# A change to a kernel

A Trainium2 kernel in raw Bass. Each change is traced through the code before it is run; then its result is given, and at the end why.

## The inputs

From the reference program:

~~~python
D_MODEL = 1024
BATCH = 1
SEQ = 256
DEPTH = 2
CHUNK = 64
MEM_LEN = 256
N_MIXERS = 2
N_A = (DEPTH + 1) // 2
N_B = DEPTH // 2
D_LRU = D_MODEL // 2
LRU_BLOCKS = 8
LRU_BLK = D_LRU // LRU_BLOCKS
CONV_WIDTH = 4
LRU_C = 8.0
FOX_HEADS = 8
FOX_HD = 64
FOX_WIDTH = FOX_HEADS * FOX_HD
Q_BLOCK = 128
XA_HEADS = 4
XA_HD = 128
XA_WIDTH = XA_HEADS * XA_HD
D_FF = 4 * D_MODEL
EPS = 1e-6
NEG_INF = -1e30
HG_HEADS = 4
HG_DIM = 128
HG_WIDTH = HG_HEADS * HG_DIM
HG_CHUNK = 64
NSA_HEADS = 8
NSA_KV_HEADS = 2
NSA_GROUP = NSA_HEADS // NSA_KV_HEADS
NSA_DIM = 64
NSA_WIDTH = NSA_HEADS * NSA_DIM
NSA_KV_WIDTH = NSA_KV_HEADS * NSA_DIM
CMP_LEN = 32
CMP_STRIDE = 16
CMP_HIDDEN = 256
SLC_LEN = 64
SLC_TOP = 16
SLC_QBLOCK = 32
WINDOW = 512
SWA_QBLOCK = 128
N_BRANCH = 3
MIX_WIDTH = HG_WIDTH + NSA_WIDTH
D_FF_2 = ((8 * D_MODEL + 3 * 256 - 1) // (3 * 256)) * 256
ROPE_THETA = 10000.0
RMS_EPS = 1e-6
NEG = -1e30
FORCED_SCORE = 1e9
IN_WIDTH = sum(IN_SPLITS)
_drawn_inputs = setup_inputs
def setup_inputs(seed=0):
    out = dict(first_inputs(seed))
    for name, value in second_inputs(seed + 1).items():
        if name != "x":
            out[name + "_2"] = value
    return out
def setup_inputs(seed=0):
    import zlib
    import numpy as np
    out = dict(_drawn_inputs(seed))
    spreads = {}
    factors = {'norm_mem': 7.459,
     'xa_q_gain': 8.0,
     'xa_k_gain': 8.0,
     'b_rgate': 31.944,
     'b_igate': 26.403,
     'fox_q_gain': 8.0,
     'fox_k_gain': 8.0,
     'hg_lb_logits_2': 28.389,
     'hg_gnorm_2': 12.535,
     'q_gain_2': 8.0,
     'k_gain_2': 8.0,
     'cmp_pe_k_2': 8.0,
     'cmp_pe_v_2': 12.547,
     'b_forget': 30.8,
     'norm_ffn_2': 6.295}
    for name, (base, spread) in spreads.items():
        noise = np.random.default_rng([zlib.crc32(name.encode()), seed]).standard_normal(out[name].shape)
        drawn = base * np.exp(spread * noise) if base else spread * noise
        out[name] = __import__('jax').numpy.asarray(drawn.astype(out[name].dtype))
    for name, factor in factors.items():
        out[name] = (out[name] * factor).astype(out[name].dtype)
    return out
~~~

## The kernel

This version passes the check below. Parts that the changes do not touch are left out, as marked.

~~~python
from contextlib import ExitStack
import concourse.bass as bass
import numpy as np
from concourse import mybir
ACT = mybir.ActivationFunctionType
ALU = mybir.AluOpType
AX = mybir.AxisListType
F32 = mybir.dt.float32
F32R = mybir.dt.float32r
U32 = mybir.dt.uint32
P = 128
T = 256
TT = T // P
D = 1024
KT = D // P
# ... lines 16 to 20 left out
NSPLIT = 5
AHEAD = NSPLIT - 1
# ... lines 23 to 62 left out
class Fill:
    def __init__(self, bank, turn):
        self.bank, self.turn, self.pos, self.need = bank, turn, None, None
def program(nc, a):
    ctx = ExitStack()
    with ctx:
# ... lines 69 to 73 left out
        xn = sb("xn", [P, TT, D])
        XT2 = sb("XT2", [P, KT, 2, T], F32R)
        XT = (XT2[:, :, 0, :], XT2[:, :, 1, :])
# ... lines 77 to 121 left out
        turn_hi = sem("turn_hi")
        events = {}
        def ev(name):
            if name not in events:
                events[name] = sem("ev_" + name)
            return events[name]
# ... lines 128 to 146 left out
        fills = {}
# ... lines 148 to 151 left out
        state = {"pos": 0, "used": 0}
# ... lines 153 to 168 left out
        xflat = xn[:, :, :].rearrange("p t d -> p (t d)")
# ... lines 170 to 181 left out
        def _(pe):
# ... lines 183 to 187 left out
            def close(name, ins):
                f = fills[name]
                ins.then_inc(bank_full[f.bank], 1)
                f.pos = state["used"] + 1 if state["pos"] else 1 - AHEAD
                f.need = state["pos"]
            def read_out(name):
                pe.wait_ge(bank_free[fills[name].bank], fills[name].turn)
            def unit(src, nk, pooled=False):
                g = state["pos"]
                units.append(src)
                state["pos"] = g + 1
# ... lines 199 to 205 left out
                hi = whi[:, g % NSPLIT, 0:nk * w].rearrange("p (k n) -> p k n", k=nk)
                lo = wlo[:, g % NSPLIT, 0:nk * w].rearrange("p (k n) -> p k n", k=nk)
                return g, hi, lo, w
            def products(out, xh, xl, wh, wl, first, last, begun=None):
                m = pe.matmul(out, xh, wh, start=first, stop=False)
# ... lines 211 to 215 left out
            def tok(pair):
                return lambda k, tt: (pair[0][:, k, tt * P:(tt + 1) * P], pair[1][:, k, tt * P:(tt + 1) * P])
            def linear(names, banks, srcs, nk, lhs, k0=0, kn=None, opened=True, closed=True, behind=None):
                kn = len(srcs) * nk if kn is None else kn
                outs = [PS[fills[n].bank] if not opened else fill(n, b) for n, b in zip(names, banks)]
                for i, src in enumerate(srcs):
                    g, hi, lo, w = unit(src, nk)
                    for j in range(nk):
                        k = k0 + i * nk + j
                        for tt, name in enumerate(names):
# ... lines 226 to 228 left out
                            m = products(outs[tt][:, 0:w], xh, xl, hi[:, j], lo[:, j],
# ... lines 230 to 234 left out
            def by_feature(names, banks, srcs, wide, behind=None):
                outs = [fill(n, b) for n, b in zip(names, banks)]
                at = lambda f: slice(f * P, (f + 1) * P)
                for i, src in enumerate(srcs):
                    g, hi, lo, w = unit(src, 2)
                    for j in range(2):
# ... lines 241 to 243 left out
                        if not wide:
                            for f, name in enumerate(names):
                                m = products(outs[f][:, 0:T], hi[:, j, at(f)], lo[:, j, at(f)], XT[0][:, k, :],
                                             XT[1][:, k, :], k == 0, k == KT - 1, begun if f == 0 else None)
# ... lines 248 to 250 left out
                        if k == KT - 1:
                            for f in range(len(names)):
                                pe.matmul(outs[f][:, 0:T], lo[:, j, at(f)], XT[0][:, k, :], start=False, stop=False)
                        for f, name in enumerate(names):
                            m = pe.matmul(outs[f][:, :], hi[:, j, at(f)], both, start=(k == 0), stop=(k == KT - 1))
# ... lines 256 to 260 left out
                        if k < KT - 1:
                            for f in range(len(names)):
                                pe.matmul(outs[f][:, 0:T], lo[:, j, at(f)], XT[0][:, k, :], start=False, stop=False)
                    if behind and i in behind:
                        behind[i]()
            def by_token(groups, between, after=False):
                held = []
                for tt in range(TT):
                    n = 0
                    for names, banks, srcs, nk, lhs, opened, closed in groups:
                        kn = len(srcs) * nk
                        for i, src in enumerate(srcs):
# ... lines 273 to 276 left out
                            g, hi, lo, w = held[n]
                            if i == 0 and opened:
                                fill(names[tt], banks[tt])
                            for j in range(nk):
# ... lines 281 to 284 left out
                                m = products(PS[fills[names[tt]].bank][:, 0:w], xh, xl, hi[:, j], lo[:, j],
# ... lines 286 to 289 left out
            def by_tile(names, banks, srcs, lhs):
                outs = [fill(n, b) for n, b in zip(names, banks)]
                for i, src in enumerate(srcs):
                    g, hi, lo, w = unit(src, 2)
                    for j in range(2):
                        k = 2 * i + j
                        for tt, name in enumerate(names):
                            xh, xl = lhs(k, tt)
                            m = products(outs[tt][:, 0:w], xh, xl, hi[:, j], lo[:, j], k == 0, k == KT - 1,
# ... lines 299 to 302 left out
            def forget_gates():
                g, hi, lo, _ = unit(a["w_f"][0], KT)
                out = fill("f", 4)
                for k in range(KT):
                    m = products(out[0:8, 0:T], hi[:, k], lo[:, k], XT[0][:, k, :], XT[1][:, k, :], k == 0, k == KT - 1,
                                 1 if k == 0 else None)
                close("f", m)
            def windows_by_unit(kv, flat):
                name = f"ch{L}.{kv}"
                out = fill(name, 3 * kv)
                for u in range(4):
                    g, hi, lo, w = unit(a[f"w_w{L}"][4 * kv + u], 4)
                    for j in range(4):
                        at = kv * 1024 + (4 * u + j) * 32
                        m = products(out[:, 0:w], flat[0][:, at:at + P], flat[1][:, at:at + P], hi[:, j], lo[:, j],
                                     u + j == 0, u + j == 6, 1 if j == 0 else None)
                        if u + j == 6:
                            close(name, m)
                    yield
            def feature_pairs(name, banks, srcs, behind):
                outs = [fill(f"{name}.{f}", b) for f, b in enumerate(banks)]
                for i, src in enumerate(srcs):
                    g, hi, lo, w = unit(src, 2)
                    for j in range(2):
                        k = 2 * i + j
                        for f in range(4):
                            at = slice(f * P, (f + 1) * P)
                            m = products(outs[f // 2][:, (f % 2) * T:(f % 2 + 1) * T], hi[:, j, at], lo[:, j, at],
                                         XT[0][:, k, :], XT[1][:, k, :], k == 0 and f % 2 == 0,
                                         k == KT - 1 and f % 2 == 1, 1 if j == 0 and f == 0 and g else None)
                            if k == KT - 1 and f % 2 == 1:
                                close(f"{name}.{f // 2}", m)
                    if i in behind:
                        behind[i]()
            def block_by_token(name, w, j, lhs, banks, between, after=False, ahead=()):
                by_token([([f"{name}.0", f"{name}.1"], banks, [a[w][4 * j + u] for u in range(4)], 2, lhs, True, True),
                          *ahead], between, after)
            def turn(name, bank, tiles):
                out = fill(name, bank)
                at = 0
                for t in tiles:
                    p, f = t.shape
# ... lines 345 to 354 stand in the diff
            def after_norm(k):
                read_out(f"n{k}.0.0")
                return {(0, 2): lambda: read_out(f"n{k}.0.1"), (0, 3): lambda: turn_norm(k, 1),
                        (1, 0): lambda: read_out(f"n{k}.1.0"), (1, 2): lambda: read_out(f"n{k}.1.1")}
            def out_rows(tag, tt, lo, bank=6):
                turn(f"{tag}.{tt}", bank + tt, [xn[:, tt, lo + j * P:lo + (j + 1) * P] for j in range(4)])
            def attend(tags, specs, between, turn_banks=(6, 7), weave=None, first=None):
                steps = steps_of(tags)
                def scores(n):
                    tag, i, tt, h0, nh, klen, _ = steps[n]
                    hd, kd, qT, kT, V, obank = specs[tag]
                    causal = ATTENTION[tag][1]
                    out = fill(f"{tag}.s{i}", 4 + n % 2)
                    for j in range(nh):
                        m = pe.matmul(out[:, j * klen:(j + 1) * klen], qT(h0 + j)[0:kd, tt * P:(tt + 1) * P],
                                      kT(h0 + j)[0:kd, 0:klen], start=(j == 0 or not causal), stop=not causal)
                    if causal:
                        last = out[:, :].rearrange("p (h k) -> p h k", h=nh)[:, :, klen - P:klen]
                        m = pe.matmul(last, identr, bc(maskr, 1, nh), start=False, stop=True)
                    close(f"{tag}.s{i}", m)
                def turns(n):
                    tag, i = steps[n][0:2]
                    read_out(f"{tag}.s{i}")
                    turn(f"{tag}.t{i}", turn_banks[n % 2], [probs(tag, n)[:, j * P:(j + 1) * P] for j in range(4)])
                def values(n):
                    tag, i, tt, h0, nh, klen, _ = steps[n]
                    hd, kd, qT, kT, V, obank = specs[tag]
                    if h0 == 0:
                        fill(f"{tag}.o{tt}", obank[tt])
                    out = PS[obank[tt]]
                    read_out(f"{tag}.t{i}")
# ... lines 386 to 395 left out
                if first:
                    first()
# ... lines 398 to 417 left out
            def mem_kv(i, tag, banks=(2, 3), behind=None):
                b = a[f"w_kv{i}"]
                j = 0 if tag == "mk" else 1
                linear([f"{tag}{i}.0", f"{tag}{i}.1"], banks, [b[4 * j + u] for u in range(4)], 2, tok(MX),
# ... lines 422 to 424 left out
            def mem_queries(i, tokens=range(TT)):
                for tt in tokens:
                    read_out(f"xq{i}.{tt}")
                    turn(f"xqT{i}.{tt}", 6 + tt,
                         [slot(MEM[i]["xq"], 1024)[:, tt * BLK + h * P:tt * BLK + (h + 1) * P] for h in range(4)])
            def mem_keys(i):
                if i == 0:
                    for tt in range(TT):
                        read_out(f"mk0.{tt}")
# ... lines 434 to 438 left out
            def mem_ready(i, upto=3):
                for n in ("xqT", "mkT", "mv")[0:upto]:
                    for tt in range(TT):
                        read_out(f"{n}{i}.{tt}")
# ... lines 443 to 446 left out
            def out_first(L, w, rows=MX):
                for nb, banks in enumerate(((0, 1), (4, 5))):
                    names = [f"out{L}.{nb}.{tt}" for tt in range(TT)]
                    for u in range(2):
                        linear(names, banks, [a[w][4 * nb + u]], 2, tok(rows), 2 * u, KT, opened=(u == 0))
                        yield
            def out_second(L, w, k, rows):
                for tt in range(TT):
                    read_out(f"{rows}.{tt}")
                late = lambda t, tt: tok(MX)(t + 4, tt)
                by_token([([f"out{L}.{nb}.{tt}" for tt in range(TT)], None, [a[w][4 * nb + 2 + u] for u in range(2)], 2, late,
                           False, True) for nb in range(2)], {(1, 3): lambda: turn_norm(k, 0)})
# ... lines 459 to 466 left out
            def mlp(L, w_in, w_out, blocks, kts, squared, k, first=(4, 5)):
                n = kts // 2
                final = blocks - 1
                def inner(j):
                    if j == 0:
                        block_by_token(f"h{L}.0", w_in, 0, tok(XT), list(first), after_norm(k), True)
# ... lines 473 to 476 left out
                def hidden_ready(j):
                    if j == 0:
                        for tt in range(TT):
                            read_out(f"ht{L}.0.{tt}")
                    else:
                        pe.wait_ge(ev("hid"), state["hid"] + j)
                def outer_part(j, nb):
                    pair = tuple(h[:, j % 2] for h in HT)
                    return ([f"y{L}.{nb}.0", f"y{L}.{nb}.1"], [2 * nb, 2 * nb + 1],
                            [a[w_out][(2 * j + nb) * n + u] for u in range(n)], 2, tok(pair), j == 0, j == final)
                def outer(j):
                    hidden_ready(j)
                    for nb in range(2):
                        names, banks, srcs, nk, lhs, opened, closed = outer_part(j, nb)
                        linear(names, banks, srcs, nk, lhs, 0, kts, opened=opened, closed=closed)
                def turned_hidden(tt):
                    if squared:
                        pe.wait_ge(ev("act"), state["act"] + tt + 1)
                    else:
                        read_out(f"h{L}.0.{tt}")
                    turn(f"ht{L}.0.{tt}", 4 + tt, [hrow[:, tt, i * P:(i + 1) * P] for i in range(kts)])
                next_norm = {(1, 3): lambda: turn_norm(k + 1, 0)} if k + 1 < 10 else {}
                for j in range(blocks):
                    inner(j)
                    if j > 0 and (squared or j < final):
                        outer(j - 1)
                if squared:
                    hidden_ready(final)
                    by_token([outer_part(final, nb) for nb in range(2)], next_norm)
                    state["act"] += TT
                else:
                    hidden_ready(final - 1)
                    by_token([outer_part(j, nb) for j in (final - 1, final) for nb in range(2)],
                             {(0, 2): lambda: hidden_ready(final), **next_norm})
                state["hid"] += final
            state["act"] = state["hid"] = 0
# ... lines 513 to 520 stand in the diff
                normed(1, tt)
            pe.wait_ge(ev("params"), 16 * 3)
            pe.wait_ge(ev("conv"), 1)
            for g, banks in ((0, (2, 3)), (1, (6, 7))):
                for half in range(2):
                    out = fill(f"rg{g}.{half}", banks[half])
                    for j in range(2):
                        f = 2 * half + j
                        m = pe.matmul(out[:, j * T:(j + 1) * T], slot(8, 1024)[:, (4 * g + f) * P:(4 * g + f + 1) * P],
                                      slot(0, 1024)[:, f * T:(f + 1) * T], start=True, stop=True)
                    close(f"rg{g}.{half}", m)
            mem_kv(0, "mk", [0, 1])
            mem_kv(0, "mv", [2, 3], {2: lambda: mem_keys(0)})
            mem_ready(0, 2)
            out_left = out_first(0, "w_o0", tuple(h[:, 0] for h in HT))
            def mem_rows(i, tt):
                read_out(f"ma{i}.o{tt}")
                out_rows(f"mo{i}", tt, 512)
            attend(["ma0"], {"ma0": mem_spec(0)}, {1: lambda: mem_ready(0), (2, 2): lambda: (pe.wait_ge(ev("ylo"), 1), next(out_left)),
                                                   (3, 2): lambda: next(out_left)})
            for tt in range(TT):
                mem_rows(0, tt)
                next(out_left)
            for _ in out_left:
                pass
            out_second(0, "w_o0", 2, "mo0")
            mlp(0, "w_m0", "w_n0", MLP_BLOCKS, 4, True, 2)
            block_by_token("q", "w_b", 0, tok(XT), [0, 1], after_norm(3), True,
                           [(["k.0", "k.1"], [2, 3], [a["w_b"][4]], 2, tok(XT), True, False)])
            def gates_turned():
                read_out("f")
                turn("fz", 5, [slot(6, T)[0:8, tt * P:(tt + 1) * P] for tt in range(TT)])
            forget_gates()
            linear(["k.0", "k.1"], [2, 3], [a["w_b"][5 + u] for u in range(3)], 2, tok(XT), 2, KT, opened=False,
                   behind={0: lambda: (gates_turned(), turn_norm(4, 0)), 1: lambda: turn_norm(4, 1)})
# ... lines 556 to 565 left out
            def heads_turned(n, s, tt):
                pe.wait_ge(ev(("qaug", "kaug")[n == "fk"]), 1)
                if n == "fk":
                    read_out("c")
# ... lines 570 to 572 left out
            block_of("v", "w_b", 2, tok(XT), [2, 3], {2: lambda: heads_turned("fq", 4, 0), 3: lambda: heads_turned("fq", 4, 1)})
            block_of("xq1", "w_b", 3, tok(XT), [0, 1], {0: lambda: heads_turned("fk", 7, 0), 1: lambda: heads_turned("fk", 7, 1)})
            for n in ("fq", "fk"):
                for tt in range(TT):
                    for half in range(2):
                        read_out(f"{n}T.{tt}.{half}")
            for tt in range(TT):
                read_out(f"v.{tt}")
            pe.wait_ge(ev("masked"), 1)
            values_left = by_tile(["mv1.0", "mv1.1"], (2, 3), [a["w_kv1"][4 + u] for u in range(4)], tok(MX))
# ... lines 583 to 586 left out
            def fox_rows():
                for tt in range(TT):
                    read_out(f"fa.o{tt}")
                    out_rows("fo", tt, 0, 0)
            def fox_out():
                for tt in range(TT):
                    read_out(f"fo.{tt}")
                next(out_left)
            attend(["fa", "ma1"], {
# ... lines 596 to 598 left out
                "ma1": mem_spec(1)}, {3: lambda: mem_queries(1), 4: lambda: mem_keys(1), 5: lambda: mem_ready(1, 2),
                                      7: lambda: mem_ready(1), (8, 1): fox_rows, (9, 2): fox_out,
                                      10: lambda: (mem_rows(1, 0), next(out_left))},
                   weave=values_tile, first=lambda: next(values_left))
# ... lines 603 to 609 left out
            for L in (2, 3):
# ... lines 611 to 613 left out
                def cmp_turned():
                    for tt in range(TT):
                        read_out(f"A{L}.{tt}")
                    turn(f"cT{L}", 6, [slot(2, 1024)[:, tt * BLK + kv * P:tt * BLK + (kv + 1) * P]
                                       for kv in range(2) for tt in range(TT)])
                def level(l, half=0):
                    q, KS, QF = slot(8, 1024), slot(1, 1024), slot(9, 1024)
                    name = f"lev{L}.{l}"
                    if l == 0:
                        if half == 0:
                            read_out(f"hq{L}.1")
# ... lines 625 to 646 left out
                def hgrn_out(tt):
                    if tt == 0:
                        for t in range(TT):
                            read_out(f"hi{L}.{t}")
                        read_out(f"lev{L}.{LEVELS - 1}")
                    else:
                        read_out(f"lev{L}.{LEVELS}")
# ... lines 654 to 663 left out
                def ch_turned():
                    read_out(f"ch{L}.0")
                    read_out(f"ch{L}.1")
# ... lines 667 to 681 left out
                def cmp_scores(tt):
                    if tt == 0:
                        read_out(f"kcT{L}")
# ... lines 685 to 694 left out
                def cmp_out(tt):
                    if tt == 0:
                        pe.wait_ge(ev("cvals"), i + 1)
                        read_out(f"cpT{L}")
# ... lines 699 to 707 left out
                def hgrn_read():
                    for tt in range(TT):
                        read_out(f"hr{L}.{tt}")
                flat = tuple(h[:, :, :, :].rearrange("p a b c -> p (a b c)") for h in HT)
                def side():
                    yield from windows_by_unit(1, flat)
                    yield from by_tile([f"hi{L}.0", f"hi{L}.1"], (0, 1), [a[w][16 + u] for u in range(4)], tok(XT))
                    yield from by_tile([f"hg{L}.0", f"hg{L}.1"], (0, 1), [a[w][20 + u] for u in range(4)], tok(XT))
# ... lines 716 to 727 left out
                block_by_token(f"A{L}", w, 2, tok(XT), [0, 1], after_norm(k), True,
                               [(names, [2, 3], [a[f"w_d{L}"][0]], 2, tok(XT), True, False)])
                linear(names, [2, 3], [a[f"w_d{L}"][1 + u] for u in range(3)], 2, tok(XT), 2, KT, opened=False,
                       behind={0: cmp_turned})
                feature_pairs(f"hf{L}", (4, 5), [a[w][u] for u in range(4)], {})
# ... lines 733 to 735 left out
                block_of(f"nq{L}", w, 3, tok(XT), [2, 3], {1: keys_turned})
                feature_pairs(f"hq{L}", (0, 1), [a[w][4 + u] for u in range(4)],
                              {2: lambda: queries_turned(0), 3: lambda: queries_turned(1)})
                read_out(f"zT{L}.k")
                read_out(f"zT{L}.q0")
                pe.wait_ge(ev("masked"), L)
                def other_heads():
                    next(tiles_left)
                    read_out(f"zT{L}.q1")
# ... lines 745 to 761 left out
                def last_rows(tt):
                    if tt == 0:
                        read_out(f"co{L}.0")
# ... lines 765 to 788 left out
        def _(act):
            st = {"g": 0, "hi": 0}
            def splits(n):
                while st["g"] < min(n, len(units)):
                    g = st["g"]
                    w = units[g].shape[1]
                    act.wait_ge(landed[g % NRAW], 16 * (g // NRAW + 1))
                    if g >= NSPLIT:
                        act.wait_ge(unit_used, g - NSPLIT + 1)
                    act.activation(whi[:, g % NSPLIT, 0:w], raw[:, g % NRAW, 0:w], ACT.Copy).then_inc(split_hi, 1)
                    st["g"] += 1
            def full(name):
                f = fills[name]
                splits(f.pos + AHEAD)
# ... lines 803 to 809 left out
            def hi(name, dst, n=4, w=P, scale=1.0):
                ps = full(name)
                src = ps[:, 0:n * w].rearrange("p (k t) -> p k t", k=n)
                act.activation(dst, src, ACT.Copy, scale=scale).then_inc(turn_hi, 1)
# ... lines 814 to 818 left out
            def norm_hi(k, tt, pair):
                for h in range(2):
                    hi(f"n{k}.{tt}.{h}", pair[0][:, 4 * h:4 * h + 4, tt * P:(tt + 1) * P])
            def squares(tt, h, src):
                act.activation(xn[:, tt, h * BLK:(h + 1) * BLK], src[:, h * BLK:(h + 1) * BLK], ACT.Square, scale=D ** -0.5,
                               accum_out=sm("ssq", 4)[:, 2 * tt + h:2 * tt + h + 1]).then_inc(ev("ssq"), 1)
            def soft(tags, between):
                steps = steps_of(tags)
                base = cnt["s"]
                def exps(n):
                    tag, i, tt, h0, nh, klen, which = steps[n]
                    H, causal, scaled = ATTENTION[tag]
                    splits(fills[f"{tag}.s{i}"].pos + AHEAD)
# ... lines 832 to 855 left out
            def mlp_side(L, blocks, kts, squared):
# ... lines 857 to 862 left out
                for tt in range(TT):
                    hi(f"ht{L}.0.{tt}", HT[0][:, 0, 0:kts, tt * P:(tt + 1) * P], kts)
                flat = hrow[:, :, :].rearrange("p a b -> p (a b)")
                for j in range(1, blocks):
                    wide = squared or j < blocks - 1
                    for f in range(4 if wide else 2):
                        ps = full(f"h{L}.{j}.{f}")
                        if f == 0 and j > 1:
                            act.wait_ge(ev("hid"), cnt["hid"] + j - 1)
                        if wide:
                            act.activation(flat[:, f * T:(f + 1) * T], ps[:, T:2 * T], ACT.Copy).then_inc(ev("cross"), 1)
                        else:
                            act.activation(xflat[:, f * T:(f + 1) * T], ps[:, 0:T], ACT.Tanh,
                                           scale=0.5).then_inc(ev("tanh"), 1)
                    if wide and not squared:
                        for f in range(2):
                            act.wait_ge(bank_free[fills[f"h{L}.{j}.{f}"].bank], fills[f"h{L}.{j}.{f}"].turn)
                            act.activation(xflat[:, f * T:(f + 1) * T], flat[:, f * T:(f + 1) * T], ACT.Tanh,
                                           scale=0.5).then_inc(ev("tanh"), 1)
                    splits(fills[f"h{L}.{j}.3"].pos + AHEAD)
                    if wide:
                        cnt["act_of"] += 1
                        act.wait_ge(ev("act_of"), cnt["act_of"])
                    else:
                        for f in (2, 3):
                            act.wait_ge(bank_free[fills[f"h{L}.{j}.{f}"].bank], fills[f"h{L}.{j}.{f}"].turn)
                    at = 0 if squared else 2 * T
                    act.activation(HT[0][:, j % 2, 0:kts, :].rearrange("p f t -> p (f t)"),
# ... lines 891 to 896 stand in the diff
                if tt == 0:
                    copy_out("gcol", sm("gcol", KT), lambda ps: ps[:, 0:KT])
                    act.wait_ge(bank_free[fills["gcol"].bank], fills["gcol"].turn)
                for h in range(2):
                    ps = full(f"n0.{tt}.{h}")
                    for j in range(4):
# ... lines 903 to 908 stand in the diff
            act.dma_start(rowg[:, :], a["rowg"].partition_broadcast(P)).then_inc(ev("params"), 16)
            def rows_in(name, sq, dst, tokens=range(TT)):
                for tt in tokens:
                    at = slice(tt * BLK, (tt + 1) * BLK)
                    ps = full(f"{name}.{tt}")
                    act.activation(sq[:, at], ps[:, :], ACT.Square).then_inc(ev("sqf"), 1)
                    if dst is not None:
                        copy_out(f"{name}.{tt}", dst[:, at])
            rows_in("xq0", hrow[:, :, :].rearrange("p a b -> p (a b)"), slot(3, 1024))
            for tt in range(TT):
                act.wait_ge(ev("memin"), 32)
                act.wait_ge(bank_full[fills["n0.1.1"].bank], fills["n0.1.1"].turn)
                for h in range(2):
                    squares(tt, h, slot(tt, 1024))
            act.dma_start(const[:, P:], a["const"][:, P:]).then_inc(ev("tables"), 16)
            act.dma_start(w2c[:, :, :, :, :].rearrange("p a b c d -> p (a b c d)"), a["w2c"]).then_inc(ev("tables"), 16)
            act.wait_ge(ev("lamz"), 1)
            act.activation(sm("z4", 4), sm("z4", 4), ACT.Exp, scale=-1.0).then_inc(ev("lamexp"), 1)
            for tt in range(TT):
                norm_hi(1, tt, MX)
            cw, cb = cg("cw"), cg("cb")
            for f in range(4):
                ps = full(f"u.{f // 2}")
                act.activation(slot(0, 1024)[:, f * T:(f + 1) * T], ps[:, (f % 2) * T:(f % 2 + 1) * T], ACT.Identity,
                               bias=cb[:, f:f + 1], scale=cw[:, 4 * f + 3:4 * f + 4]).then_inc(ev("tap"), 1)
            mem_turned(0, 0)
            for half in range(2):
                ps = full(f"gate.{half}")
                act.activation(slot(10, 1024)[:, half * BLK:(half + 1) * BLK], ps[:, :], ACT.Square).then_inc(ev("gsq"), 1)
# ... lines 938 to 958 left out
            splits(fills["mk0.0"].pos + 1)
# ... lines 960 to 962 left out
            splits(fills["mk0.0"].pos + 2)
# ... lines 964 to 984 left out
            for tt in range(TT):
                hi(f"mo0.{tt}", MX[0][:, 4:8, tt * P:(tt + 1) * P])
            def norm_x(rows, lastturn, k):
                for tt in range(TT):
                    for nb in range(2):
                        f = fills[f"{rows}.{nb}.{tt}"]
                        splits(fills[f"{rows}.1.1"].pos + AHEAD if tt else f.pos + AHEAD)
# ... lines 992 to 996 left out
                    norm_hi(k, tt, XT)
# ... lines 998 to 1035 left out
            soft(["fa", "ma1"], {0: lambda: rows_in("xq1", squares_, slot(3, 1024), (0,)),
                                 1: lambda: rows_in("xq1", squares_, slot(3, 1024), (1,)),
                                 3: lambda: mem_turned(1, 0), 4: lambda: mem_keys_in(1), 6: mem_rows_in,
                                 8: lambda: [hi(f"fo.{tt}", MX[0][:, 0:4, tt * P:(tt + 1) * P]) for tt in range(TT)]})
            for tt in range(TT):
                hi(f"mo1.{tt}", MX[0][:, 4:8, tt * P:(tt + 1) * P])
            norm_x("out1", "mo1.1", 5)
            mlp_side(1, MLP_BLOCKS, 4, True)
            for L in (2, 3):
# ... lines 1045 to 1115 left out
                def values_in():
                    for tt in range(TT):
                        copy_out(f"hi{L}.{tt}", slot(4, 1024)[:, tt * BLK:(tt + 1) * BLK])
# ... lines 1119 to 1134 left out
                def rows_hi(n, tt):
                    if n == "hr":
                        hi(f"hr{L}.{tt}", MX[0][:, 0:4, tt * P:(tt + 1) * P], scale=sm("gncol", 2)[:, i:i + 1])
                    else:
                        hi(f"nr{L}.{tt}", MX[0][:, 4:8, tt * P:(tt + 1) * P])
# ... lines 1140 to 1150 left out
            splits(len(units))
        @block.gpsimd
        def _(pool):
            pool.memset(powc[:, :], -0.5).then_inc(ev("powc"), 1)
            def load_gain(k):
                if k > 1:
                    pool.wait_ge(ev("xn"), 4 * k)
# ... lines 1158 to 1263 left out
        def _(dve):
            st = {"g": 0, "hi": 0}
            def splits(n):
                while st["g"] < min(n, st.get("cap", len(units)), len(units)):
                    g = st["g"]
                    st["g"] += 1
                    if g in pool_units:
                        continue
                    w = units[g].shape[1]
                    dve.wait_ge(split_hi, g + 1)
                    dve.tensor_tensor(wlo[:, g % NSPLIT, 0:w], raw[:, g % NRAW, 0:w],
                                      whi[:, g % NSPLIT, 0:w].bitcast(F32), ALU.subtract).then_inc(split_lo, 1)
            def full(name, further=NSPLIT):
                f = fills[name]
                splits(min(f.pos + AHEAD, f.need + further))
# ... lines 1279 to 1284 left out
            def lo(name, pair, sl, n=4, further=NSPLIT, scale=None):
                st["hi"] += 1
                ps = full(name, further)
                dve.wait_ge(turn_hi, st["hi"])
# ... lines 1289 to 1294 left out
            def norm_rows(k, tt, src):
# ... lines 1296 to 1299 left out
                if k == 0:
                    for h in range(2):
                        at = slice(h * BLK, (h + 1) * BLK)
                        dve.tensor_scalar(xn[:, tt, at], src[:, at], sm("ssq", 4)[:, 2 * tt + 1:2 * tt + 2], None,
                                          ALU.mult).then_inc(ev("xn"), 1)
                    return
                dve.wait_ge(ev("gain"), 16 * k)
                for h in range(2):
                    at = slice(h * BLK, (h + 1) * BLK)
                    dve.scalar_tensor_tensor(xn[:, tt, at], src[:, at], sm("ssq", 4)[:, 2 * tt + 1:2 * tt + 2],
                                             gain[:, at], ALU.mult, ALU.mult).then_inc(ev("xn"), 1)
# ... lines 1311 to 1319 left out
            def norm_x(rows, k):
                residual(rows, 0, 1)
                norm_rows(k, 0, x[:, 0, :])
                norm_lo(k, 0, XT, 3)
                residual(rows, 1, 1)
                splits(fills[f"{rows}.1.1"].need + 4)
                norm_rows(k, 1, x[:, 1, :])
                norm_lo(k, 1, XT, 1 if k in NORMS_OF_MLP else 2)
# ... lines 1328 to 1331 left out
            def soft(tags, between, slowly=False):
                steps = steps_of(tags)
                for n, (tag, i, tt, h0, nh, klen, which) in enumerate(steps):
# ... lines 1335 to 1345 left out
                    st["cap"] = fills[f"{steps[n + 1][0]}.s{steps[n + 1][1]}"].pos + AHEAD if n + 1 < len(steps) else len(units)
# ... lines 1347 to 1349 left out
                    splits(min(f.pos + AHEAD, f.need + n + 1) if slowly else f.pos + AHEAD)
                    st["cap"] = len(units)
# ... lines 1352 to 1380 left out
            def mlp_side(L, blocks, kts, squared, acts):
# ... lines 1382 to 1399 left out
                for j in range(1, blocks):
# ... lines 1401 to 1411 left out
                        else:
                            acts["t"] += 2
                            dve.wait_ge(ev("tanh"), acts["t"])
                            step(dve.scalar_tensor_tensor(th_, th_, 1.0, gate_, ALU.add, ALU.mult))
                            dve.scalar_tensor_tensor(up_, th_, 0.5, up_, ALU.mult, ALU.mult).then_inc(ev("act_of"), 1)
                    else:
                        dve.wait_ge(ev("hid"), acts["hid"] + j - 1)
                        for f in range(2):
                            gate, up = full(f"h{L}.{j}.{f}"), full(f"h{L}.{j}.{2 + f}")
                            silu(th_[:, f * T:(f + 1) * T], up_[:, f * T:(f + 1) * T], gate[:, 0:T], up[:, 0:T],
                                 f"h{L}.{j}.{f}", f"h{L}.{j}.{2 + f}")
                        for f in range(2):
                            dve.wait_ge(bank_free[fills[f"h{L}.{j}.{2 + f}"].bank], fills[f"h{L}.{j}.{2 + f}"].turn)
                    splits(fills[f"h{L}.{j}.3"].pos + AHEAD)
                    st["hi"] += 1
                    dve.wait_ge(turn_hi, st["hi"])
                    at = 0 if squared else 2 * T
                    dve.tensor_tensor(HT[1][:, j % 2, 0:kts, :].rearrange("p f t -> p (f t)"), flat[:, at:at + kts * T],
                                      HT[0][:, j % 2, 0:kts, :].rearrange("p f t -> p (f t)").bitcast(F32),
                                      ALU.subtract).then_inc(ev("hid"), 1)
                acts["hid"] += blocks - 1
            def log1p(dst, z, w, t):
                chain(dve, "v_chain", dve.tensor_scalar(t, z, 2.0, None, ALU.add))
                chain(dve, "v_chain", dve.reciprocal(t, t))
                chain(dve, "v_chain", dve.tensor_tensor(w, z, t, ALU.mult))
                chain(dve, "v_chain", dve.tensor_tensor(t, w, w, ALU.mult))
                chain(dve, "v_chain", dve.tensor_scalar(dst, t, 1.0 / 15, None, ALU.mult))
                for n in (13, 11, 9, 7, 5, 3):
                    chain(dve, "v_chain", dve.scalar_tensor_tensor(dst, dst, 1.0 / n, t, ALU.add, ALU.mult))
# ... lines 1441 to 1457 stand in the diff
                norm_rows(1, tt, slot(tt, 1024))
            dve.wait_ge(ev("params"), 16 * 3)
            lam = cg("lam")
            z, w4, t4, l4 = sm("z4", 4), sm("w4", 4), sm("t4", 4), sm("l4", 4)
            step(dve.tensor_scalar(z, lam, -1.0, None, ALU.mult))
            dve.tensor_tensor(z, z, lam, ALU.max).then_inc(ev("lamz"), 1)
            gain_column(sm("mgcol", 2)[:, 0:1], P, rg("xaq0"), rg("xak0"))
            dve.tensor_scalar(sm("hb", 8)[:, 0:8], cg("br", 0, 8), 0.5, None, ALU.mult).then_inc(ev("hb"), 1)
            fox_sums(1, sm("cq", 16)[:, 0:8], hq(8, P).rearrange("p n d -> p (n d)"), P, P ** -0.5)
            norm_lo(1, 0, MX)
            norm_lo(1, 1, MX)
            uc, cw = slot(0, 1024), cg("cw")
            for s in (1, 2, 3):
                for f in range(4):
                    if s == 1:
                        ps = full(f"u.{f // 2}")
                        dve.wait_ge(ev("tap"), f // 2 * 2 + 2)
                    c = (f % 2) * T
                    m = dve.scalar_tensor_tensor(uc[:, f * T + s:(f + 1) * T], PS[fills[f"u.{f // 2}"].bank][:, c:c + T - s],
                                                 cw[:, 4 * f + 3 - s:4 * f + 4 - s], uc[:, f * T + s:(f + 1) * T],
                                                 ALU.mult, ALU.add)
                    if s < 3:
                        step(m)
                    elif f % 2:
# ... lines 1482 to 1489 stand in the diff
            step(dve.tensor_tensor(l4, l4, t4, ALU.add))
            step(dve.tensor_scalar(sm("lc", 4), l4, -4.0, None, ALU.mult))
            dve.tensor_scalar(sm("lh", 4), l4, -2.0, None, ALU.mult).then_inc(ev("lru_c"), 1)
            splits(fills["gate.1"].pos)
            gt, s8, om, ti = slot(10, 1024), slot(8, 1024), slot(4, 1024), slot(2, 1024)
            decay, th = slot(7, 1024), slot(11, 1024)
            for half in range(2):
                at = slice(half * BLK, (half + 1) * BLK)
                ps = full(f"gate.{half}")
                dve.wait_ge(ev("gsq"), half + 1)
                dve.scalar_tensor_tensor(gt[:, at], gt[:, at], 1.0 / 0.044715, ps[:, :], ALU.add, ALU.mult).then_inc(ev("gcub"), 1)
            splits(fills["rg1.1"].pos + AHEAD)
            dve.wait_ge(bank_free[fills["rg1.1"].bank], fills["rg1.1"].turn)
            dve.wait_ge(bank_free[fills["rg1.0"].bank], fills["rg1.0"].turn)
            step(dve.scalar_tensor_tensor(uc, ti, 1.0, uc, ALU.add, ALU.mult))
            dve.wait_ge(ev("decay2"), 1)
            dve.tensor_tensor(s8, om, th, ALU.mult).then_inc(ev("b2"), 1)
            splits(fills["mk0.0"].pos)
            dve.wait_ge(ev("bsq"), 1)
            step(dve.tensor_tensor(uc, uc, s8, ALU.mult))
            for f in range(4):
                if f < 3:
                    splits(fills["mk0.0"].pos + f)
                step(dve.tensor_tensor_scan(om[:, f * T:(f + 1) * T], decay[:, f * T:(f + 1) * T],
                                            uc[:, f * T:(f + 1) * T], 0.0, ALU.mult, ALU.add))
            def scaled(dst, src, r, n, hd):
                dve.wait_ge(ev("frstd"), n)
                return dve.tensor_tensor(dst, src.rearrange("p (n d) -> p n d", d=hd), bc(r, 2, hd), ALU.mult)
            fox_sums(2, sm("rk8", 8), hq(8, P).rearrange("p n d -> p (n d)"), P)
            splits(fills["mk0.1"].pos + AHEAD)
            splits(fills["mv0.1"].pos)
# ... lines 1521 to 1538 left out
            soft(["ma0"], {1: second_gains, 3: lambda: rows_out(["ma0"], "ma0", 0, xn[:, 0, 512:1024])}, True)
            rows_out(["ma0"], "ma0", 1, xn[:, 1, 512:1024])
# ... lines 1541 to 1547 left out
            splits(fills["q.1"].pos + 1)
            norm_rows(4, 1, slot(9, 1024))
            squares_ = hrow[:, :, :].rearrange("p a b -> p (a b)")
            splits(fills["q.1"].pos + AHEAD)
# ... lines 1552 to 1557 left out
            splits(fills["k.1"].pos + AHEAD)
# ... lines 1559 to 1572 left out
            splits(fills["mk1.0"].pos)
# ... lines 1574 to 1577 left out
            splits(fills["mk1.1"].pos + AHEAD)
            fox_sums(5, sm("rk8", 8), slot(11, 1024), P)
            mk_ = slot(5, 1024)
            splits(fills["v.0"].pos)
# ... lines 1582 to 1584 left out
            def fox_rows(tt):
                rows_out(x1, "fa", tt, xn[:, tt, 0:512])
            soft(x1, {2: lambda: fox_sums(6, sm("cq", 16)[:, 0:8], squares_, P, P ** -0.5), 3: lambda: fox_rows(0), 5: lambda: dve.wait_ge(ev("frstd"), 6),
                      7: lambda: fox_rows(1),
                      9: lambda: ([lo(f"fo.{tt}", MX, lambda t: t[:, 0:4, tt * P:(tt + 1) * P]) for tt in range(TT)],
                                  rows_out(x1, "ma1", 0, xn[:, 0, 512:1024]))})
            rows_out(x1, "ma1", 1, xn[:, 1, 512:1024])
# ... lines 1592 to 1595 left out
            for L in (2, 3):
# ... lines 1597 to 1614 left out
                def freed(name):
                    splits(fills[name].pos + AHEAD)
# ... lines 1617 to 1633 left out
                def windows_lo():
                    splits(fills[f"hf{L}.0"].pos)
# ... lines 1636 to 1697 left out
                def advance(l):
# ... lines 1699 to 1702 left out
                    splits(f.need)
# ... lines 1704 to 1716 left out
                    splits(f.pos + AHEAD)
# ... lines 1718 to 1729 left out
                def key_sums():
                    splits(fills[f"kvc{L}"].pos + AHEAD)
# ... lines 1732 to 1769 left out
                def hgrn_sums(tt):
                    splits(fills[f"ho{L}.{tt}"].pos + AHEAD)
# ... lines 1772 to 1778 left out
                def hgrn_rows(tt):
# ... lines 1780 to 1782 left out
                    for h in range(4):
                        at = slice(tt * BLK + h * P, tt * BLK + (h + 1) * P)
                        m = dve.scalar_tensor_tensor(xn[:, tt, h * P:(h + 1) * P], ho[:, at],
# ... lines 1786 to 1789 left out
                def branch(b, tt):
# ... lines 1791 to 1793 left out
                    dst = xn[:, tt, 512:1024]
# ... lines 1795 to 1803 left out
                def cmp_add(tt):
                    ps = full(f"co{L}.{tt}")
                    dst = xn[:, tt, 512:1024]
# ... lines 1807 to 1852 left out
def _constants():
# ... lines 1854 to 1865 left out
    def angles(pos):
        return (pos.astype(np.float32)[:, None] * freqs[None, :]).astype(np.float32)
# ... lines 1868 to 1884 left out
def kernel(**inputs):
# ... lines 1886 to 1912 left out
    arr["w_a"] = _units(cat([wa[:, 0:512], wa[:, 1024:1536], wa[:, 512:1024]], axis=1), 2)
# ... lines 1914 to 1944 left out
~~~

## The check

Each version is built for the chip and then run in the instruction-level simulator with its race detector on. The run must end, and the outputs must be finite and agree with the reference within bounds. A version can fail by a data race, a semaphore race, a deadlock, NaN or inf, wrong values, a read of memory that it has not written, or a refusal by the build. The simulator fills memory that was never written with NaN and refuses most reads of bytes that still belong to an earlier tile. The race detector takes semaphore waits and drains, with what follows from them, as order. Queue order serves between TensorE's matmuls and transposes, except in the row-tile case below; on another engine it does not order a compute instruction's write after an earlier compute instruction's read, whatever the distance. It also counts as data races, when nothing orders them, two engines on one PSUM bank and 32-partition quadrant, reads included; two matmuls from different row tiles of one tiling mode into one bank and quadrant; and two Pool instructions in which different Q7 cores both read or both write the same 16 partitions, the cores being counted from each operand's start partition. A wait on an engine's compute instruction covers its earlier compute instructions. Most reads of SBUF or PSUM bytes last written under another tensor's name are refused, padding included.

## Change 1, to the kernel above

~~~diff
--- before.py
+++ after.py
@@ -345,10 +345,10 @@
                     m = pe.transpose(out[0:f, at:at + p], t, ident[0:p, 0:p])
                     at += P
                 close(name, m)
-            def turn_norm(k, tt):
+            def turn_norm(k, tt, first=6):
                 for h in range(2):
                     pe.wait_ge(ev("xn"), 4 * k + 2 * tt + h + 1)
-                    turn(f"n{k}.{tt}.{h}", 6 + h, [xn[:, tt, (4 * h + j) * P:(4 * h + j + 1) * P] for j in range(4)])
+                    turn(f"n{k}.{tt}.{h}", first + h, [xn[:, tt, (4 * h + j) * P:(4 * h + j + 1) * P] for j in range(4)])
             def normed(k, tt):
                 for h in range(2):
                     read_out(f"n{k}.{tt}.{h}")
@@ -513,8 +513,11 @@
             pe.wait_ge(ev("grow"), 16)
             turn("gcol", 5, [sm("grow", P)[0:KT, :]])
             turn_norm(0, 0)
-            block_by_token("xq0", "w_a", 1, tok(XT), [0, 1], after_norm(0))
-            feature_pairs("u", (2, 3), [a["w_a"][u] for u in range(4)], {2: lambda: turn_norm(1, 0), 3: lambda: turn_norm(1, 1)})
+            pe.wait_ge(ev("x0lo"), 1)
+            block_by_token("xq0", "w_a", 1, tok(XT), [0, 1],
+                           {(0, 1): lambda: read_out("n0.0.0"), (0, 2): lambda: (read_out("n0.0.1"), turn_norm(0, 1)),
+                            (1, 0): lambda: read_out("n0.1.0"), (1, 2): lambda: read_out("n0.1.1")})
+            feature_pairs("u", (2, 3), [a["w_a"][u] for u in range(4)], {2: lambda: turn_norm(1, 0), 3: lambda: turn_norm(1, 1, 0)})
             feature_pairs("gate", (4, 5), [a["w_a"][8 + u] for u in range(4)],
                           {0: lambda: mem_queries(0, (0,)), 1: lambda: mem_queries(0, (1,))})
             for tt in range(TT):
@@ -891,6 +894,8 @@
                                    flat[:, at:at + kts * T], ACT.Copy).then_inc(turn_hi, 1)
                 cnt["hid"] += blocks - 1
             for tt in range(TT):
+                if tt == 1:
+                    splits(2)
                 act.wait_ge(ev(f"xin{tt}"), 16)
                 for h in range(2):
                     squares(tt, h, x[:, tt, :])
@@ -903,6 +908,8 @@
                         k = 4 * h + j
                         m = act.activation(XT[0][:, k, tt * P:(tt + 1) * P], ps[:, j * P:(j + 1) * P], ACT.Copy,
                                            scale=sm("gcol", KT)[:, k:k + 1])
+                        if tt == 0 and k == 1:
+                            m.then_inc(ev("x0hi"), 1)
                     m.then_inc(turn_hi, 1)
             act.dma_start(colg[:, :], a["colg"]).then_inc(ev("params"), 16)
             act.dma_start(slot(8, 1024), a["wgate"]).then_inc(ev("params"), 16)
@@ -1441,17 +1448,26 @@
                 chain(dve, "v_chain", dve.scalar_tensor_tensor(dst, dst, 1.0, w, ALU.add, ALU.mult))
                 chain(dve, "v_chain", dve.tensor_scalar(dst, dst, 2.0, None, ALU.mult))
             for tt in range(TT):
+                if tt == 1:
+                    splits(2)
                 norm_rows(0, tt, x[:, tt, :])
                 dve.wait_ge(bank_free[fills["gcol"].bank], fills["gcol"].turn)
                 for h in range(2):
                     st["hi"] += 1
                     name = f"n0.{tt}.{h}"
                     ps = full(name)
-                    dve.wait_ge(turn_hi, st["hi"])
+                    if tt == 0 and h == 0:
+                        dve.wait_ge(ev("x0hi"), 1)
+                    else:
+                        dve.wait_ge(turn_hi, st["hi"])
                     for j in range(4):
                         k, at = 4 * h + j, slice(tt * P, (tt + 1) * P)
+                        if tt == 0 and k == 2:
+                            dve.wait_ge(turn_hi, st["hi"])
                         m = dve.scalar_tensor_tensor(XT[1][:, k, at], ps[:, j * P:(j + 1) * P], sm("gcol", KT)[:, k:k + 1],
                                                      XT[0][:, k, at].bitcast(F32), ALU.mult, ALU.subtract)
+                        if tt == 0 and k == 1:
+                            m.then_inc(ev("x0lo"), 1)
                     free(name, m)
             splits(fills["xq0.1"].pos + AHEAD)
             for tt in range(TT):
@@ -1482,8 +1498,10 @@
                         free(f"u.{f // 2}", m, True)
                     else:
                         step(m)
-                splits(fills["u.1"].pos + AHEAD + s - 1)
+                if s < 3:
+                    splits(fills["u.1"].pos + AHEAD + s - 1)
             dve.memset(sm("one", 1), 1.0).then_inc(ev("conv"), 1)
+            splits(fills["u.1"].pos + AHEAD + 2)
             dve.wait_ge(ev("lamexp"), 1)
             log1p(l4, z, w4, t4)
             step(dve.tensor_scalar(t4, lam, -1.0, 0.0, ALU.mult, ALU.max))
~~~

### Trace

1. The diff, hunk by hunk.
 - `turn_norm` gains `first=6`, so the transpose bank becomes `first + h`.
 - PE prologue: `ev("x0lo")` is waited for, `read_out("n0.0.0")` moves to key (0, 1), and n1.1 turns into banks 0 and 1.
 - ACT: `splits(2)` at `tt == 1`.
 - ACT: `ev("x0hi")` is incremented on the activation for tt 0, k 1.
 - DVE: `splits(2)` at `tt == 1`. For tt 0, h 0 it waits for `x0hi`, then for `turn_hi` at k 2. `x0lo` is incremented at k 1.
 - DVE conv: the third `splits` moves behind the `conv` memset.

2. `turn_norm` default. Every call without the third argument still uses banks 6 and 7. n0.0.0 is therefore in bank 6 and n0.0.1 in bank 7. Only `turn_norm(1, 1, 0)` changes, to banks 0 and 1.

3. Does PE start its first matmuls with XT complete enough? Unit 0 with tt 0 covers k = 0 and 1. `pe.wait_ge(ev("x0lo"), 1)` needs DVE's write of `XT[1][:, 1, 0:128]`. The wait covers DVE's k 0 as well. DVE had waited for `x0hi`, carried by ACT's k 1 activation, which covers ACT's k 0. Thus XT[0] and XT[1] at k 0 and 1 are both ordered before the matmuls. Unit 1 (k 2, 3) has the key (0, 1), `read_out("n0.0.0")`. The keys fit the pattern of `after_norm`, where (0, 2) guards k 4 and (1, 0) guards the first unit of token tile 1. The lines of `by_token` that call the keys are left out, but that pattern places them before the unit. This hand-over holds.

4. Can the new waits form a cycle? For n0.0.h no unit has been taken, so `f.pos = 1 - AHEAD = -3`, and `full` calls `splits(1)` on ACT. DVE calls `splits(min(1, 5))`, also 1. Unit 0 is split before `x0hi` and `x0lo`, so PE's unit 0 has its operands. At tt 1 both engines call `splits(2)`. Unit 1 needs only `landed[1 % NRAW]`, and since 1 < NSPLIT = 5 there is no `unit_used` wait. DVE needs `split_hi` 2, and ACT issues it before its own tt 1 work. PE reaches (0, 2) with units 0 and 1 available, and `turn_norm(0, 1)` waits for `xn` 3 and 4 from DVE's tt 1 `norm_rows`, which now follows `splits(2)`. Nothing there waits for PE, so no cycle appears.

5. Semaphore counts. `x0hi` and `x0lo` each have one increment, of value 1, from one engine, and one waiting engine. On ACT, k 1 is not the last `j`, so the activation for j 1 carries `x0hi` alone and the one for j 3 carries `turn_hi`. On DVE, `free(name, m)` attaches to j 3 and `x0lo` to j 1. No instruction receives both. `turn_hi` for h 0 still has the value `st["hi"] = 1`, waited for at k 2.

6. Now the DVE loop against the ACT loop for tt 0, h 0. ACT runs:
 - j 0: `act.activation(XT[0][:, 0, 0:128], ps[:, 0:128], ...)`, reading bank 6
 - j 1: reads `ps[:, 128:256]`, increments `x0hi`
 - j 2: reads `ps[:, 256:384]`
 - j 3: reads `ps[:, 384:512]`, increments `turn_hi`

 DVE runs:
 - wait `x0hi` >= 1
 - j 0: `dve.scalar_tensor_tensor(XT[1][:, 0, at], ps[:, 0:128], ...)`, reading bank 6
 - j 1: reads `ps[:, 128:256]`, increments `x0lo`
 - wait `turn_hi` >= 1
 - j 2, j 3

 Is ACT's j 2 or j 3 read ordered with DVE's j 0 or j 1 read? DVE's j 0 is after ACT's j 1 only. ACT has no wait on DVE between j 1 and j 3, since the loop body is the activation alone. DVE waits for `turn_hi` only at k 2, which is after its j 0 and j 1. The two pairs are unordered both ways.

7. Do those accesses share a bank and quadrant? Both `ps` are the tensor of fill n0.0.0, which is bank 6. One bank is 2 KiB, 512 fp32 values, and j 0 to 3 at 512 bytes each fill exactly that one bank. Both reads span partitions 0 to 127, so all four quadrants are shared. The columns differ, but the Trainium skill's PSUM page says two engines reading one bank and quadrant collide even on disjoint columns, reads against reads included. The check counts this as a data race too. The old code placed `dve.wait_ge(turn_hi, st["hi"])` ahead of all four DVE reads, and that is precisely the wait now moved behind two of them.

8. Does another wait close the gap incidentally? Before the loop, DVE waits for gcol's `bank_free`, which ACT raises before its n0.0.0 activations. `full(name)` waits for PE's fill and for split work of unit 0, where ACT's split is also issued before j 0. None of these covers ACT's j 2 or j 3. The gap stays open.

9. The remaining h and tt keep the full `turn_hi` wait before the DVE reads: for (0, 1), (1, 0) and (1, 1) the `else` branch runs and `tt == 0 and k == 2` is false. They are ordered as before.

10. n1.1 in banks 0 and 1. These last held xq0.0 and xq0.1, which ACT's `rows_in("xq0", ...)` copies out before `norm_hi(1, ...)`. ACT needs nothing of n1 to get there. The wait inside `fill` is in left-out lines, though `fill` takes the bank number and turns are counted per bank. Readers use `fills[name].bank`, so they follow the new bank. The next fill there is mk0.

11. The moved conv split only delays work units; `conv` itself is raised earlier, after the s = 3 taps, with the memset still behind them on DVE. DVE's split does not wait for anything that PE withholds behind `conv`, as far as the printed lines show.

12. Weighing: the hand-over to PE and the split order hold. The overlap of ACT's reads j 2 and 3 with DVE's reads j 0 and 1 on bank 6 exists on every schedule, since no semaphore path joins them, and it comes in the very first norm. The forecast is a data race by PSUM bank conflict.

Verdict before the run: it fails with a data race (chance of passing: 4 in 100).

### Result

The version failed with a data race.

~~~text
PsumBankConflict: PSUM bank conflict (core 0): DVE READ(ps6) and the earlier Activation READ(ps6) both use PSUM bank 6, partitions 0-31, and nothing orders them: the earlier instruction is Activation instruction #8 and engine DVE is only synchronized with Activation instructions through #6.
Prior Instruction I-8893 : ACT Activation out=[dt.float32r@XT2_set+1536:[[4096, 128], [1, 128]]] in=[dt.float32@ps6_set+384:[[512, 128], [1, 128]], 0, dt.float32@small_set+541:[[1330, 128], [1, 1]], 0] func=ActivationFunctionType.Copy  update:S[turn_hi]++1
Current Instruction I-11515 : DVE TensorScalarPtr wait:S[ev_x0hi]>=1 out=[dt.float32r@XT2_set+256:[[4096, 128], [1, 128]]] in=[dt.float32@ps6_set:[[512, 128], [1, 128]], dt.float32@small_set+538:[[1330, 128], [1, 1]], dt.float32@XT2_set:[[4096, 128], [1, 128]]] op0=AluOpType.mult reverse0=False op1=AluOpType.subtract reverse1=False apply_transpose=False is_tensor_scalar_addr=False is_scalar_tensor_tensor=True is_tensor_tensor_scan=False negate_second_output=False 
~~~

## Trying a fix

Step 6 of the trace found this fault. The message's I-8893 is ACT's j 2 read at `ps6_set+384`, 256 plus 128 for its channel-side slice only if j is 3: the offset 384 is j 3, Activation instruction #8. I-11515 is DVE's j 0, ordered through #6 by `S[ev_x0hi]>=1`. DVE needs `turn_hi` before j 0; `x0lo` can stay early.

~~~diff
--- before.py
+++ after.py
@@ -909,6 +909,4 @@
                         m = act.activation(XT[0][:, k, tt * P:(tt + 1) * P], ps[:, j * P:(j + 1) * P], ACT.Copy,
                                            scale=sm("gcol", KT)[:, k:k + 1])
-                        if tt == 0 and k == 1:
-                            m.then_inc(ev("x0hi"), 1)
                     m.then_inc(turn_hi, 1)
             act.dma_start(colg[:, :], a["colg"]).then_inc(ev("params"), 16)
@@ -1457,12 +1455,7 @@
                     name = f"n0.{tt}.{h}"
                     ps = full(name)
-                    if tt == 0 and h == 0:
-                        dve.wait_ge(ev("x0hi"), 1)
-                    else:
-                        dve.wait_ge(turn_hi, st["hi"])
+                    dve.wait_ge(turn_hi, st["hi"])
                     for j in range(4):
                         k, at = 4 * h + j, slice(tt * P, (tt + 1) * P)
-                        if tt == 0 and k == 2:
-                            dve.wait_ge(turn_hi, st["hi"])
                         m = dve.scalar_tensor_tensor(XT[1][:, k, at], ps[:, j * P:(j + 1) * P], sm("gcol", KT)[:, k:k + 1],
                                                      XT[0][:, k, at].bitcast(F32), ALU.mult, ALU.subtract)
~~~

Every DVE read of bank 6 now follows ACT's j 3 through `turn_hi`, so no pair of reads stays open. `x0lo` still hands k 0 and 1 to PE before DVE's j 2 and 3, and covers ACT's writes through DVE's wait. `turn_hi` keeps its count. The remaining risk lies in parts the first fault may have hidden: the left-out order of keys in `by_token`, and n1.1 in banks 0 and 1. Both looked sound, so a pass is likely. Chance of passing: 85 in 100.

The patched version passed the check.

The run confirms that `turn_hi` before all four DVE reads removes the conflict; the patched version was not run on a chip. The patch cures the fault and gives up the overlap of DVE's j 0 and 1 with ACT's j 2 and 3, so `x0lo` also comes only after ACT's j 3. In the cause, "ACT's j 2 read at `ps6_set+384`" and "256 plus 128 for its channel-side slice" are false: 384 = 3·128, which is j 3. No hunk was tested alone.

## Why change 1 failed

The rule, from the Trainium skill's PSUM page and the check, is that two engines need order per bank and quadrant, reads included. Before the change, `dve.wait_ge(turn_hi, st["hi"])` ahead of the `j` loop gave that order. A chip is exposed too: the page reports ScalarE-read with VectorE-read on one bank and quadrant raising `PSUM_COLLISION`, mostly with wrong data, when the streams overlap. This kernel on a chip: not run.

The trace in hindsight. Steps 6 and 7 decided it, and step 8 ruled out the other waits. Step 12 overstates: "exists on every schedule" is false for the overlap. What holds on every schedule is the missing order; whether the reads overlap in time depends on timing.

Steps 3 and 4 rested on the left-out lines of `by_token` for when the keys run, and step 10 on the left-out `fill`. The patched version keeps the `x0lo` hand-over, `splits(2)`, banks 0 and 1 for `n1.1` and the moved conv split, so those doubts are settled in the simulator only.

To carry over. When a wait or an increment between two engines that use one PSUM bank is moved, check that every access of the one engine to that bank and quadrant is still ordered, one way or the other, with every access of the other there, reads included and even if the columns are disjoint.
